# A change to a kernel

A Trainium2 kernel in Tile. Each change is traced through the code before it is run; then its result is given, and at the end why.

## The inputs

From the reference program:

~~~python
D_MODEL = 2048
BATCH = 1
SEQ = 256
DEPTH = 2
GRID_W = 64
CTX_LEN = 256
N_EVEN = (DEPTH + 1) // 2
N_ODD = DEPTH // 2
POOL_WINDOWS = (2, 4, 8, 16)
N_POOL = 4
POOL_W = D_MODEL // 2
POOL_GROUP = POOL_W // N_POOL
RWKV_W = D_MODEL // 2
RWKV_HEAD = 64
RWKV_HEADS = RWKV_W // RWKV_HEAD
LORA_W = 64
GN_EPS = 64e-5
ATT_HEADS = 16
HEAD_DIM = D_MODEL // ATT_HEADS
KV_HEADS = 4
GROUP = ATT_HEADS // KV_HEADS
ATT_W = ATT_HEADS * HEAD_DIM
KV_W = KV_HEADS * HEAD_DIM
AXIS_DIM = HEAD_DIM // 2
ROPE_THETA = 10000.0
Q_BLOCK = 128
EV_GATE_W = POOL_W + RWKV_W
EV_IN = POOL_W + 3 * RWKV_W + 4 * LORA_W + EV_GATE_W
EV_SPLITS = (POOL_W, POOL_W + RWKV_W, POOL_W + 2 * RWKV_W, POOL_W + 3 * RWKV_W,
             POOL_W + 3 * RWKV_W + 2 * LORA_W, POOL_W + 3 * RWKV_W + 4 * LORA_W)
OD_IN = ATT_W + 2 * KV_W + ATT_W
DEEPNORM_ALPHA = (2 * DEPTH) ** 0.25
DEEPNORM_BETA = (8 * DEPTH) ** -0.25
DEPTH_2 = 1
N_MEM = 256
D_MIX = D_MODEL
GROUP_W = D_MIX // 4
GLA_HEADS = 4
def setup_inputs(seed=0):
    out = dict(first_inputs(seed))
    for name, value in second_inputs(seed + 1).items():
        if name != "x":
            out[name + "_2"] = value
    return out
def setup_inputs(seed=0):
    import zlib
    import numpy as np
    out = dict(_drawn_inputs(seed))
    spreads = {}
    factors = {'c_ctx': 2.729,
     'mod_b': 8.0,
     'pool_scale': 8.0,
     'rw_mu_lora': 4.712,
     'rw_w2': 8.0,
     'rw_a0': 8.0,
     'rw_k_k': 8.0,
     'rw_k_a': 7.379,
     'rw_gn_g': 8.0,
     'rw_gn_b': 8.0,
     'q_norm_g': 8.0,
     'k_norm_g': 8.0,
     'gla_gk_b_2': 5.535,
     'gla_norm_g_2': 8.0,
     'hy_ffn_b1_2': 8.0,
     'hy_ffn_b2_2': 7.44,
     'hy_sin_freq_2': 8.0,
     'grp_norm_g_2': 4.238,
     'mem_norm_g_2': 8.0,
     'final_norm_g_2': 2.741}
    for name, (base, spread) in spreads.items():
        noise = np.random.default_rng([zlib.crc32(name.encode()), seed]).standard_normal(out[name].shape)
        drawn = base * np.exp(spread * noise) if base else spread * noise
        out[name] = __import__('jax').numpy.asarray(drawn.astype(out[name].dtype))
    for name, factor in factors.items():
        out[name] = (out[name] * factor).astype(out[name].dtype)
    return out
~~~

## The kernel

This version passes the check below. Parts that the changes do not touch are left out, as marked.

~~~python
import math
import numpy as np
import concourse.bass as bass
import concourse.tile as tile
from concourse import mybir
from concourse.bass import ds, ts
F32 = mybir.dt.float32
F32R = mybir.dt.float32r
F16 = mybir.dt.float16
BF16 = mybir.dt.bfloat16
AF = mybir.ActivationFunctionType
ALU = mybir.AluOpType
# ... lines 13 to 15 left out
MUL, ADD, SUB, MAX, MIN = ALU.mult, ALU.add, ALU.subtract, ALU.max, ALU.min
P = 128
# ... lines 18 to 20 left out
CH = 64
NCH = 8
# ... lines 23 to 116 left out
class _U:
    def __init__(u, p, d, raw, OUT):
        u.p, u.d, u.raw, u.OUT = p, d, raw, OUT
class _K:
# ... lines 121 to 123 left out
        s.tc, s.nc, s.I, s.O, s.dbg = tc, tc.nc, I, O, dbg
    def T(s, tag, shape, dt=F32, bufs=1):
        return s.pool.tile(list(shape), dt, tag=tag, name=tag, bufs=bufs)
    def PS(s, tag, shape=(128, 512), dt=F32):
        return s.psum.tile(list(shape), dt, tag=tag, name=tag, bufs=s.psb[tag])
    def dump(s, name, ap, view=lambda o: o):
        if s.dbg and name in s.O:
            s.nc.sync.dma_start(view(s.O[name]), ap)
    def wload(s, src, k, c):
        nc = s.nc
        raw = s.T("raw", [P, k, c], bufs=s.nraw)
# ... lines 135 to 142 left out
        for k0 in range(0, n, 8):
# ... lines 144 to 148 left out
    def formB(s, W, c0, toks, accs, nk=KT, sub=2):
# ... lines 150 to 160 left out
        nc, I = s.nc, s.I
# ... lines 162 to 235 left out
    def par(s, name, i, src=None):
        g, r = s.pcol[name]
        if src is None:
            return s.PT[:, g, r + i:r + i + 1]
        return src[:, r + i:r + i + 1]
    def mod_prep(s):
        nc, I = s.nc, s.I
# ... lines 243 to 245 left out
        th = s.T("cth", [32, 128])
        nc.scalar.activation(th, cr, AF.Tanh, scale=0.5)
        nc.vector.scalar_tensor_tensor(th, th, 1.0, cr, ADD, MUL)
        nc.vector.tensor_scalar(th, th, 0.5, None, MUL)
        ps = s.PS("sc")
        nc.tensor.transpose(ps[:, 0:32], th, s.ident[0:32, 0:32])
        s.S4 = s.T("S4", [P, 16, 4], F32R)
        for w in range(2):
            nc.scalar.copy(s.S4[:, :, w], ps[:, 16 * w:16 * w + 16])
            nc.vector.tensor_sub(s.S4[:, :, 2 + w], ps[:, 16 * w:16 * w + 16], s.S4[:, :, w].bitcast(F32))
        s.MOD = [s.T("MOD%d" % l, [P, 2, 16, 2]) for l in range(2)]
        s.gsc = [s.dpool.tile([2, 2048], F32, tag="g%d" % l, name="g%d" % l) for l in range(2)]
    def mod(s, l, j0, j1):
        nc, I = s.nc, s.I
        for j in range(j0, j1):
            acc = s.PS("acc")
            for kc in range(8):
                hi, lo = s.wload(I["mod_w"][l, kc * 256:(kc + 1) * 256, j * 512:(j + 1) * 512].rearrange("(k p) c -> p k c", p=P), 2, 512)
                for kk in range(2):
                    k = kc * 2 + kk
                    nc.tensor.matmul(acc[0:4], s.S4[:, k], hi[:, kk], start=k == 0, stop=False)
                    nc.tensor.matmul(acc[0:4], s.S4[:, k], lo[:, kk], start=False, stop=k == 15)
            r5 = s.T("pv0", [5, 512])
            nc.scalar.dma_start(r5[4:5], I["mod_b"][l:l + 1, j * 512:(j + 1) * 512])
            nc.vector.tensor_copy(r5[0:4], acc[0:4])
            ps = s.PS("sc")
            if j < 8:
                for q in range(4):
                    nc.tensor.matmul(ps[:, 2 * q:2 * q + 2], r5[:, q * 128:(q + 1) * 128], s.sel, start=True, stop=True)
                dst = s.MOD[l][:, j // 4, 4 * (j % 4):4 * (j % 4) + 4, :]
                src = ps[:, 0:8].rearrange("p (a b) -> p a b", b=2)
# ... lines 277 to 290 stand in the diff
            row, c = [], 0
            while c < 2048:
                tag, n = tags[pos]
                pos += 1
                xt = s.T(tag, [P, n])
                nc.sync.dma_start(xt, src[0, (t % 2) * 128:(t % 2) * 128 + 128, c:c + n])
                row += [xt[:, i * 128:(i + 1) * 128] for i in range(n // 128)]
                c += n
            toks.append(row)
        s.AH = s.T("AH", [P, 16, 512], F32R)
        s.AL = s.T("AL", [P, 16, 512], F32R)
        for k in range(16):
            ps = s.PS("sc")
            for t in range(4):
                nc.tensor.transpose(ps[:, t * 128:(t + 1) * 128], toks[t][k], s.ident)
            tmp = s.T("tb", [P, 512])
            for w in range(2):
                sl = slice(256, 512) if w == 0 else slice(0, 256)
                sh, sc = s.MOD[0][:, 0, k, w:w + 1], s.MOD[0][:, 1, k, w:w + 1]
                nc.vector.tensor_scalar(tmp[:, sl], ps[:, sl], sc, sh, MUL, ADD)
            nc.scalar.copy(s.AH[:, k], tmp)
            nc.vector.tensor_sub(s.AL[:, k], tmp, s.AH[:, k].bitcast(F32))
    def evac_pad(s, tag, acc):
        nc = s.nc
        t = s.T(tag, [P, 2, 258])
        nc.vector.memset(t[:, :, 0:1], 0.0)
        nc.vector.memset(t[:, :, 257:258], 0.0)
        nc.scalar.copy(t[:, :, 1:257], acc.rearrange("p (a b) -> p a b", a=2))
        return t
    def shift(s, out, raw, d, mu, om, rows=slice(0, 128)):
        nc = s.nc
        nb = raw[rows, :, 0:256] if d == 0 else raw[rows, :, 2:258]
        t = s.T("tb", [P, 2, 256])
        nc.scalar.activation(t[rows], nb, AF.Copy, scale=mu)
        nc.vector.scalar_tensor_tensor(out[rows].rearrange("p (a b) -> p a b", a=2), raw[rows, :, 1:257], om, t[rows], MUL, ADD)
    def l0_lora(s):
        nc, W = s.nc, s.I["ev_w_in"][0]
        tw = s.T("TW", [P, 2, 512])
        s.TW, s.TA = tw[:, 0], tw[:, 1]
        for w, out in ((0, s.TW), (1, s.TA)):
            acc = s.PS("acc")
            s.formA(W, 4096 + 128 * w, 128, s.AH, s.AL, acc)
            raw = s.evac_pad("r0", acc)
            for d in range(2):
                rows = slice(64 * d, 64 * d + 64)
                s.shift(out, raw, d, s.par("mul", w)[rows], s.par("mul", w, s.PM)[rows], rows)
        nc.scalar.activation(s.TW, s.TW, AF.Tanh)
# ... lines 338 to 359 stand in the diff
        inv = s.T("inv", [P, 256])
        nc.scalar.dma_start(inv, I["kinv"][g:g + 1, :].broadcast_to([P, 256]))
# ... lines 362 to 368 stand in the diff
            s.formA(I["ev_w_in"][0], 128 * f, 128, s.AH, s.AL, acc)
            u = s.T("pu", [P, 2, 256 + 2 * LP])
# ... lines 371 to 377 stand in the diff
                nc.vector.tensor_add(cur[:, :, 0:L - n], src[:, :, 0:L - n], src[:, :, n:L])
                n, L = 2 * n, L - n
            o = cur[:, :, LP - w // 2:LP - w // 2 + 256]
            nc.vector.tensor_tensor(o, o, inv[:, None, :].broadcast_to([P, 2, 256]), MUL)
# ... lines 382 to 398 stand in the diff
        NC, C = NCH, CH
        hs = s.hs
        v3 = lambda t: t.rearrange("p (c t) -> p c t", c=NC)
        R, K, V = s.T("rs", [P, 512]), s.T("ks", [P, 512]), s.T("vs", [P, 512])
        for n, (o, rw) in enumerate(zip((R, K, V), raw)):
            i = d * 24 + n * 8 + p
            s.shift(o, rw, d, s.par("mu", i), s.par("mu", i, s.PM))
        w2 = s.T("w2", [P, 2, 128])
# ... lines 407 to 413 stand in the diff
        nc.vector.tensor_scalar(L, L, 1.0, None, ADD)
        A = s.T("aa", [P, 512])
# ... lines 416 to 422 stand in the diff
        Wi = s.T("wi", [P, 512])
        if d == 0:
            nc.vector.memset(W65[:, :, 0:1], 1.0)
            Wc, Wp, We = W65[:, :, 1:65], W65[:, :, 0:64], W65[:, :, 64:65]
        else:
            nc.vector.memset(W65[:, :, 64:65], 1.0)
            Wc, Wp, We = W65[:, :, 0:64], W65[:, :, 1:65], W65[:, :, 0:1]
        nc.scalar.activation(Wc, v3(S2), AF.Exp, scale=-c2)
        nc.scalar.activation(Wi, S2, AF.Exp, scale=c2)
        KK = s.T("kk", [P, 512])
        nc.scalar.activation(KK, K, AF.Copy, scale=s.par("kk", p))
        sq = s.T("tb", [P, 512])
        nc.scalar.activation(sq, KK, AF.Square)
        ps = s.PS("sc")
        nc.tensor.matmul(ps, s.blk, sq, start=True, stop=True)
        rn = s.T("rn", [P, 512])
        nc.scalar.activation(rn, ps, AF.Sqrt, bias=s.eps[:, 0:1])
        nc.vector.reciprocal(rn, rn)
        nc.vector.tensor_tensor(KK, KK, rn, MUL)
        m = s.T("tb", [P, 512])
        nc.vector.tensor_scalar(m, A, s.par("ka", p, s.PH), s.par("ka", p, s.PHM), MUL, ADD)
        KP = s.T("kp", [P, 512])
        nc.vector.tensor_tensor(KP, K, m, MUL)
        rk = s.T("tb", [P, 512])
        nc.vector.scalar_tensor_tensor(rk, R, s.par("rk", p), KP, MUL, MUL)
        ps = s.PS("sc")
        nc.tensor.matmul(ps, s.blk, rk, start=True, stop=True)
        if d == 0:
            nc.vector.tensor_tensor(OUT, ps, V, MUL)
        else:
            t = s.T("tb", [P, 512])
            nc.vector.tensor_tensor(t, ps, V, MUL)
            nc.vector.tensor_tensor(OUT, OUT, t, ADD)
        STK = s.T("S8", [P, 2, NC, 2, C])
        BK = s.T("BK", [P, NC, 2, C])
        BH = s.T("BH", [P, NC, 2, C])
        for h in range(2):
            nc.vector.tensor_tensor(STK[hs[h], h, :, 0, :], v3(KK)[hs[h]], Wp[hs[h]], MUL)
            nc.vector.tensor_tensor(STK[hs[h], h, :, 1, :], v3(R)[hs[h]], Wc[hs[h]], MUL)
        nc.vector.scalar_tensor_tensor(KK, A, 1.0, KK, ADD, MUL)
        nc.vector.scalar_tensor_tensor(BK[:, :, 0, :], v3(KK), -0.5, v3(Wi), MUL, MUL)
# ... lines 464 to 470 stand in the diff
        hs, osd = s.hs, s.osd
        fl = lambda t: t.rearrange("p c a t -> p c (a t)")
        UV = s.T("UV", [P, 2, NC, C])
        ZV = s.T("ZV", [P, 2, NC, C])
        BT = s.T("BT", [P, 2, NC, C])
        for g in range(2):
            cs = slice(4 * g, 4 * g + 4)
            ps = s.PS("sc", (P, 4, 128))
            for c in range(4):
                nc.tensor.transpose(ps[:, c], fl(BH)[:, 4 * g + c], s.ident)
            nc.scalar.copy(BT[:, :, cs, :].rearrange("p h c k -> p c h k"), ps.rearrange("p c (h k) -> p c h k", h=2))
        ps = s.PS("sc", (P, 4, 128))
        for c in range(4):
            nc.tensor.transpose(ps[:, c], V[:, c * 128:(c + 1) * 128], s.ident)
        pv = ps.rearrange("p c (h v) -> p c h v", h=2)
        for q in range(2):
# ... lines 487 to 493 stand in the diff
            for g in range(2):
                cs = slice(4 * g, 4 * g + 4)
                ps = s.PS("sc", (P, 4, 128))
                for c in range(4):
                    cc = 4 * g + c
                    nc.tensor.matmul(ps[:, c], fl(BK)[hs[h], cc], STK[hs[h], h, cc].rearrange("p a t -> p (a t)"), start=True, stop=True)
                bc = lambda a: a[:, None, :].broadcast_to([64, 4, a.shape[1]])
                nc.vector.tensor_tensor(AT[hs[h], cs, :], ps[0:64, :, 0:64], bc(mk[0:64, 0:64]), MUL)
                nc.vector.tensor_tensor(STK[osd[h], h, cs].rearrange("p c a t -> p c (a t)"), ps[64:128], bc(mk[64:128]), MUL)
                nc.vector.tensor_tensor(AB[:, h, cs, :], ps[0:64, :, 64:128], bc(mk[0:64, 64:128]), MUL)
        u.UV, u.ZV, u.BT, u.AT, u.AB = UV, ZV, BT, AT, AB
    def wkv_inv(s, u):
        nc, d, AT = s.nc, u.d, u.AT
        NC, C = NCH, CH
        hs = s.hs
        AT16 = s.T("at16", [P, NC, C], F16)
        nc.scalar.copy(AT16, AT)
        T16, Y16 = s.T("t16", [P, NC, C], F16), s.T("y16", [P, NC, C], F16)
        X16 = s.T("x16", [P, NC, C], F16)
        b8 = lambda a: a[:, None, :].broadcast_to([P, NC, C])
        def units(ps, l, r):
            for h in range(2):
                for c in range(NC):
                    nc.tensor.matmul(ps[hs[h], c], l(hs[h], c), r(hs[h], c), start=True, stop=True)
        ps = s.PS("iv", (P, NC, C))
        units(ps, lambda q, c: AT16[q, c], lambda q, c: s.id16[q])
        nc.vector.tensor_tensor(T16, ps, b8(s.lv[d][0]), MUL)
# ... lines 521 to 527 stand in the diff
            nc.vector.tensor_tensor(X16, px, b8(s.lv[d][l]), MUL)
            pt = s.PS("iv", (P, NC, C))
            units(pt, lambda q, c: Y16[q, c], lambda q, c: X16[q, c])
            py = s.PS("iv", (P, NC, C))
            units(py, lambda q, c: X16[q, c], lambda q, c: Y16[q, c])
            nc.vector.tensor_tensor(T16 if l < 5 else T32, pt, T16, ADD)
            nc.vector.tensor_tensor(Y16 if l < 5 else Y32, py, Y16, ADD)
        for it in range(2):
            dt = F16 if it == 0 else BF16
            Yc = s.T("y16", [P, NC, C], dt)
            nc.scalar.copy(Yc, Y32)
            E = s.T("x16", [P, NC, C], dt)
            D = s.T("tb", [P, NC, C])
            nc.vector.tensor_tensor(D, b8(s.id64), T32, SUB)
            pe = s.PS("iv", (P, NC, C))
            units(pe, lambda q, c: AT[q, c], lambda q, c: T32[q, c])
            nc.vector.tensor_tensor(E, pe, D, ADD)
            py = s.PS("iv", (P, NC, C))
            units(py, lambda q, c: E[q, c], lambda q, c: Yc[q, c])
            if it == 0:
                pt = s.PS("iv", (P, NC, C))
                units(pt, lambda q, c: Yc[q, c], lambda q, c: E[q, c])
                nc.vector.tensor_tensor(T32, pt, T32, ADD)
            nc.vector.tensor_tensor(Y32, py, Y32, ADD)
        u.Y32 = Y32
    def wkv_chain(s, u):
        nc, d = s.nc, u.d
        C = CH
        hs = s.hs
        UV, ZV, BT, AB, STK, We, Y32 = u.UV, u.ZV, u.BT, u.AB, u.STK, u.We, u.Y32
        order = list(range(8)) if d == 0 else [3, 2, 1, 0, 7, 6, 5, 4]
        for h in range(2):
            nc.vector.memset(ZV[hs[h], h, order[0], :], 0.0)
        YB = s.PS("yb")
        for n, c in enumerate(order):
            pr = s.PS("ch")
            for h in range(2):
                nc.tensor.matmul(pr[hs[h], 0:64], STK[:, h, c, 0, :], ZV[:, h, c, :], start=True, stop=True)
            R1 = s.T("R1", [P, 64], bufs=2)
            nc.scalar.copy(R1, pr[:, 0:64])
            for h in range(2):
                nc.tensor.matmul(pr[hs[h], 64:128], Y32[hs[h], c], R1[hs[h]], start=True, stop=True)
            nc.scalar.copy(UV[0:64, 0, c, :], pr[0:64, 64:128])
            nc.vector.tensor_copy(UV[0:64, 1, c, :], pr[64:128, 64:128])
            if n < 7:
                for h in range(2):
                    nc.tensor.matmul(pr[hs[h], 192:256], BT[:, h, c, :], UV[:, h, c, :], start=True, stop=True)
                for h in range(2):
                    nc.vector.scalar_tensor_tensor(ZV[hs[h], h, order[n + 1], :], ZV[hs[h], h, c, :], We[hs[h], c], pr[hs[h], 192:256], MUL, ADD)
            for h in range(2):
                o = YB[hs[h], c * C:(c + 1) * C]
                nc.tensor.matmul(o, UV[0:64, h, c, :], AB[:, h, c, :], start=True, stop=False)
                nc.tensor.matmul(o, ZV[:, h, c, :], STK[:, h, c, 1, :], start=False, stop=True)
# ... lines 581 to 587 stand in the diff
        nc.tensor.matmul(ps, s.blk, YS, start=True, stop=True)
        nc.vector.scalar_tensor_tensor(YS, ps, -1.0 / 64, YS, MUL, ADD)
        sq = s.T("tb", [P, 512])
        nc.scalar.activation(sq, YS, AF.Square)
        ps = s.PS("sc")
        nc.tensor.matmul(ps, s.blk, sq, start=True, stop=True)
        rn = s.T("rn", [P, 512])
        nc.scalar.activation(rn, ps, AF.Sqrt, bias=s.eps[:, 1:2], scale=1.0 / 64)
        nc.vector.reciprocal(rn, rn)
        nc.vector.tensor_tensor(YS, YS, rn, MUL)
        nc.vector.tensor_scalar(YS, YS, s.par("gng", d * 8 + p), s.par("gnb", d * 8 + p), MUL, ADD)
# ... lines 599 to 626 stand in the diff
    def layer_norm_rows(s, pieces):
        nc = s.nc
        st = s.T("bn", [P, 4, 6], bufs=2)
        for n in range(4):
            nc.vector.bn_stats(st[:, n], pieces[n])
        mv = s.T("mv", [P, 3], bufs=2)
# ... lines 633 to 636 left out
    def affine_rows(s, l, rows):
        nc, I = s.nc, s.I
        for n in range(4):
            g, b = s.T("rn", [P, 512]), s.T("cat", [P, 512])
# ... lines 641 to 645 left out
    def toT(s, rows, dst, scale, bias):
        nc = s.nc
        for k in range(0, 16, 2):
            ps = s.PS("sc", (P, 2, 256))
            for kk in range(2):
                for t in range(2):
                    nc.tensor.transpose(ps[:, kk, t * 128:(t + 1) * 128], rows[t][(k + kk) // 4][:, ((k + kk) % 4) * 128:((k + kk) % 4 + 1) * 128], s.ident)
            if bias is None:
                for kk in range(2):
                    nc.scalar.activation(dst[:, 0, k + kk], ps[:, kk], AF.Copy, scale=scale(k + kk))
                    nc.vector.scalar_tensor_tensor(dst[:, 1, k + kk], ps[:, kk], scale(k + kk), dst[:, 0, k + kk].bitcast(F32), MUL, SUB)
            else:
                tmp = s.T("tb", [P, 2, 256])
                for kk in range(2):
                    nc.vector.tensor_scalar(tmp[:, kk], ps[:, kk], scale(k + kk), bias(k + kk), MUL, ADD)
                nc.scalar.copy(dst[:, 0, k:k + 2], tmp)
# ... lines 662 to 664 left out
    def split(s, dst, f, src):
        s.nc.scalar.copy(dst[:, 0, f], src)
        s.nc.vector.tensor_sub(dst[:, 1, f], src, dst[:, 0, f].bitcast(F32))
    def l0_out(s):
        nc, I = s.nc, s.I
# ... lines 670 to 676 stand in the diff
        Z = [[], [], [], []]
        for t, tags in enumerate(((("UV", 2), ("ZV", 2)), (("BT", 2), ("rs", 1), ("ks", 1)), (("S8", 4),), (("BK", 2), ("BH", 2)))):
            for tag, n in tags:
                z = s.T(tag, [P, n * 512])
                c = len(Z[t]) * 512
                src = I["ctx"] if t < 2 else I["x"]
                nc.sync.dma_start(z, src[0, (t % 2) * 128:(t % 2) * 128 + 128, c:c + n * 512])
                Z[t] += [z[:, i * 512:(i + 1) * 512] for i in range(n)]
# ... lines 685 to 691 stand in the diff
                tmp = s.T("tb", [P, 512])
                nc.vector.tensor_tensor(tmp, accs[t], gb[1 if t < 2 else 0], MUL)
                nc.vector.scalar_tensor_tensor(Z[t][n], Z[t][n], ALPHA, tmp, MUL, ADD)
        gb1 = s.T("gb1", [P, 2, 2, 16])
        g0, r0 = s.pcol["lng"]
        b0, q0 = s.pcol["lnb"]
        for w in range(2):
            sc, sh = s.MOD[1][:, 1, :, w], s.MOD[1][:, 0, :, w]
            nc.vector.tensor_tensor(gb1[:, w, 0], s.PT[:, g0, r0:r0 + 16], sc, MUL)
            nc.vector.tensor_tensor(gb1[:, w, 1], s.PT[:, b0, q0:q0 + 16], sc, MUL)
            nc.vector.tensor_tensor(gb1[:, w, 1], gb1[:, w, 1], sh, ADD)
# ... lines 703 to 710 left out
        for t in range(2):
            for n in range(4):
                s.dump("x1", s.X[t][n], lambda o: o[t * 128:(t + 1) * 128, n * 512:(n + 1) * 512])
    def rope_tables(s, g, tc, tsn):
        nc, I = s.nc, s.I
        C, S = s.T(tc, [P, 2, 128]), s.T(tsn, [P, 2, 128])
        nc.scalar.dma_start(C, I["krope"][0].rearrange("(t p) d -> p t d", p=P))
        nc.scalar.dma_start(S, I["krope"][1].rearrange("(t p) d -> p t d", p=P))
        gb, gsw = s.T("kp", [P, 128]), s.T("rn", [P, 2, 2, 32])
# ... lines 720 to 748 left out
    def l1(s):
        nc, I = s.nc, s.I
        W = I["od_w_in"][0]
# ... lines 752 to 758 left out
        s.formB(W, 2048, tk, accs)
        KTs = [s.T("UV", [P, 2, 512]), s.T("ZV", [P, 2, 512])]
        for t in range(4):
            r = s.head_rstd(accs[t])
            kn = s.T("kp", [P, 512])
            nc.vector.tensor_tensor(h4(kn), h4(accs[t]), r[:, :, None].broadcast_to([P, 4, 128]), MUL)
            kr = s.T("kk", [P, 512])
# ... lines 766 to 770 left out
            for h in range(4):
                nc.tensor.transpose(ps[:, h], kr[:, h * 128:(h + 1) * 128], s.ident)
            for h in range(2):
# ... lines 774 to 780 stand in the diff
        CAT = s.T("AL", [P, 2, 16, 256], F32R)
        for j in range(4):
            accs = [s.PS("acc"), s.PS("acc")]
            s.formB(W, 512 * j, tk, accs)
            qT = s.T("BT", [P, 4, 256])
            rq = []
            for t in range(2):
                r = s.head_rstd(accs[t])
                nc.vector.tensor_scalar(r, r, 128.0 ** -0.5, None, MUL)
                rq.append(r)
                qr = s.T("kk", [P, 512])
# ... lines 792 to 795 left out
                nc.scalar.copy(qT[:, :, t * 128:(t + 1) * 128], ps)
            for h in range(4):
                f = 4 * j + h
                acc = s.PS("acc")
                s.formA(W, 3072 + 128 * f, 128, s.HL[:, 0], s.HL[:, 1], acc[:, 0:256])
                sg = s.T("sg", [P, 256])
                th = s.T("cat", [P, 256])
                nc.scalar.activation(th, acc[:, 0:256], AF.Tanh, scale=0.5)
                nc.vector.scalar_tensor_tensor(sg, th, 1.0, acc[:, 0:256], ADD, MUL)
# ... lines 805 to 836 left out
    def proj_ln(s, W, CAT):
        nc = s.nc
        for n in range(4):
            accs = [s.PS("acc"), s.PS("acc")]
            s.formB(W, n * 512, s.toks(CAT), accs)
            gb = s.T("pv0", [P, 512])
# ... lines 843 to 850 left out
    def proj_add(s, W, CAT, nk=KT):
# ... lines 852 to 858 left out
    def rms_rows(s, rows):
        nc = s.nc
        out = []
        for t, pc in enumerate(rows):
            ss = s.T("sm4", [P, 4], bufs=4)
# ... lines 864 to 871 left out
    def rms_T(s, rows, par, i0, dst):
        nc = s.nc
        rs = s.rms_rows(rows)
# ... lines 875 to 885 left out
    def mem_kv(s):
        nc, I = s.nc, s.I
# ... lines 888 to 895 left out
        rs = s.rms_rows(rows)
# ... lines 897 to 903 left out
    def mem_k(s, f):
        nc = s.nc
        acc = s.PS("acc")
        s.formA(s.I["w_xkv_2"][0], 128 * f, 128, s.MT[:, 0], s.MT[:, 1], acc[:, 0:256])
        o = s.T("op", [P, 256], bufs=2)
        nc.scalar.copy(o, acc[:, 0:256])
        nc.scalar.dma_start(s.kTd[f], o)
# ... lines 911 to 931 left out
    def hy_filters(s):
        nc, I = s.nc, s.I
# ... lines 934 to 944 left out
        for l, (w, x, b) in enumerate(((w1[0:33], ft, 0), (w2, None, 1))):
            ps = s.PS("ch")
            nc.tensor.matmul(ps[0:64, 0:256], w, x if l == 0 else hh[0], start=True, stop=True)
            h = s.T("pu" if l == 0 else "pv0", [64, 256])
            nc.vector.tensor_scalar(h, ps[0:64, 0:256], pr[:, b:b + 1], pr[:, 2:3], ADD, MUL)
            s.sin(h, 64)
            hh.append(h)
        s.Fd = s.dpool.tile([2, 5, P, 512], F32, tag="Fd", name="Fd")
# ... lines 953 to 955 left out
        for o in range(2):
            hs = []
            for d, tag in ((0, "BT"), (1, "TW")):
                c0 = (2 * o + d) * 512
                w3 = s.T("sg", [64, 512])
                nc.scalar.dma_start(w3, I["hy_ffn_w3_2"][0, :, c0:c0 + 512])
                dc = s.T("cat", [P, 512])
# ... lines 963 to 965 left out
                for t in range(2):
                    wn = s.T("tb", [P, 512])
                    nc.scalar.activation(wn, dc, AF.Exp, scale=tm[:, t:t + 1])
# ... lines 969 to 971 left out
                hs.append(h)
            tiles = []
            for m in range(4):
                ps = s.PS("iv")
# ... lines 976 to 982 stand in the diff
            nc.scalar.copy(ap, tiles[0])
            nc.vector.tensor_copy(ap[0:1], tiles[2][0:1])
            nc.vector.memset(tiles[2][0:1], 0.0)
            for m, t in enumerate(tiles + [ap]):
                nc.scalar.dma_start(s.Fd[o, m], t)
    def conv3(s, out, pad, name, f, nf):
        nc = s.nc
        nc.scalar.activation(out, pad[:, 0:256], AF.Copy, scale=s.par(name, f))
        nc.vector.scalar_tensor_tensor(out, pad[:, 1:257], s.par(name, nf + f), out, MUL, ADD)
        nc.vector.scalar_tensor_tensor(out, pad[:, 2:258], s.par(name, 2 * nf + f), out, MUL, ADD)
    def colsA(s, c0, m=128):
        acc = s.PS("acc")
        s.formA(s.I["w_in_2"][0], c0, m, s.H[:, 0], s.H[:, 1], acc[0:m, 0:256])
        return acc[0:m, 0:256]
    def group_rms(s, Y, gname, gi, f0):
        nc = s.nc
        ps = s.PS("ch")
        for i in range(4):
            sq = s.T("cat", [P, 256])
# ... lines 1002 to 1006 left out
        for i in range(4):
            g = s.par(gname, gi + i)
            nc.scalar.activation(s.MIX[:, 0, f0 + i], Y[:, i], AF.Copy, scale=g)
            nc.vector.scalar_tensor_tensor(s.MIX[:, 1, f0 + i], Y[:, i], g, s.MIX[:, 0, f0 + i].bitcast(F32), MUL, SUB)
            s.dump("mix", s.MIX[:, 0, f0 + i].bitcast(F32), lambda o: o[f0 + i])
    def hyena(s):
        nc, I = s.nc, s.I
        outs = []
        for b, tag in enumerate(("UV", "ZV", "BT")):
            o = s.T(tag, [P, 4, 256])
            for i in range(4):
                acc = s.colsA(2080 + 512 * b + 128 * i)
                u = s.T("pu", [P, 258])
                nc.vector.memset(u[:, 0:1], 0.0)
                nc.vector.memset(u[:, 257:258], 0.0)
                nc.scalar.copy(u[:, 1:257], acc)
                s.conv3(o[:, i], u, "hcv", 4 * b + i, 12)
            outs.append(o)
# ... lines 1025 to 1028 left out
        for q, tag in enumerate(("kk", "kp")):
            di = s.T(tag, [P, 2, 256])
            nc.sync.dma_start(di, I["kidft"][q * 256:(q + 1) * 256].rearrange("(m p) t -> p m t", p=P))
# ... lines 1032 to 1038 stand in the diff
            zt = [s.T(tag, [P, 512]) for tag in ("wi", "aa")]
            for t in range(2):
                ps = s.PS("sc", (P, 4, 128))
                for i in range(4):
                    nc.tensor.transpose(ps[:, i], Z[:, i, t * 128:(t + 1) * 128], s.ident)
                nc.scalar.copy(zt[t], ps.rearrange("p i c -> p (i c)"))
            Yf = []
            for m in range(2):
# ... lines 1047 to 1052 left out
                yr, yi = s.T("r0" if m == 0 else "k0", [P, 512]), s.T("v0" if m == 0 else "w65", [P, 512])
                tmp = s.T("tb", [P, 512])
# ... lines 1055 to 1058 left out
                tmp = s.T("tb", [P, 512])
                nc.vector.tensor_tensor(tmp, zi, A2, MUL)
                nc.vector.tensor_tensor(yi, yi, tmp, ADD)
                Yf.append((yr, yi))
# ... lines 1063 to 1071 left out
        nc, I = s.nc, s.I
# ... lines 1073 to 1109 left out
    def gla(s):
        nc, I = s.nc, s.I
        hs = [slice(0, 64), slice(64, 128)]
        acc = s.colsA(1536, 32)
        lr = s.T("pu", [32, 256])
        nc.scalar.copy(lr, acc)
        gw = s.T("pw", [32, 2, 256])
# ... lines 1117 to 1119 left out
        Q, K = s.T("r0", [P, 2, 256]), s.T("k0", [P, 2, 256])
        for t in range(2):
# ... lines 1122 to 1124 left out
            nc.scalar.copy(K[:, t], acc)
        accs = [s.PS("acc"), s.PS("acc")]
        s.formB(I["w_in_2"][0], 512, s.toks(s.H), accs)
        V = [s.T(tag, [P, 512]) for tag in ("rs", "ks")]
        for t in range(2):
            nc.scalar.copy(V[t], accs[t])
        SG = s.T("BT", [P, 4, 256])
        for h in range(4):
            acc = s.colsA(1024 + 128 * h)
            th = s.T("cat", [P, 256])
            nc.scalar.activation(th, acc, AF.Tanh, scale=0.5)
            nc.vector.scalar_tensor_tensor(SG[:, h], th, 1.0, acc, ADD, MUL)
# ... lines 1137 to 1143 stand in the diff
                ps = s.PS("ch")
                nc.tensor.matmul(ps[:, 0:256], gw[:, d, t * 128:(t + 1) * 128], lr, start=True, stop=True)
                z = s.T("wi", [P, 256])
                nc.vector.tensor_scalar(z, ps[:, 0:256], s.par("gkb", 2 * d + t), None, ADD)
                e = s.T("aa", [P, 256])
                nc.scalar.activation(e, z, AF.Abs)
                nc.scalar.activation(e, e, AF.Exp, scale=-1.0)
# ... lines 1151 to 1153 left out
                b = s.T("kk", [P, 256])
# ... lines 1155 to 1160 left out
                qe = s.T(qe_tags[d, t], [P, 2, 256])
                nc.scalar.activation(qe[:, 0], b, AF.Exp)
                nc.vector.tensor_tensor(qe[:, 0], qe[:, 0], Q[:, t], MUL)
                x = s.T("tb", [P, 256])
                nc.vector.tensor_tensor(r4(x), b4, bc(ref), SUB)
                qh, kh = s.T("kp", [P, 2, 256]), None
                nc.scalar.activation(qh[:, 0], x, AF.Exp)
                nc.scalar.activation(qh[:, 1], x, AF.Exp, scale=-1.0)
                nc.vector.tensor_tensor(qh[:, 0], qh[:, 0], Q[:, t], MUL)
                nc.vector.tensor_tensor(qh[:, 1], qh[:, 1], K[:, t], MUL)
                x = s.T("tb", [P, 256])
# ... lines 1172 to 1178 left out
                nc.scalar.copy(kT, ps[:, :, 0:128])
                dk = s.T("sm4", [P, 4], bufs=4)
                nc.scalar.activation(dk, last.rearrange("p c o -> p (c o)"), AF.Exp)
                mk = s.m2[d][:, 64:128] if d == 0 else s.m2[d][:, 0:64]
                for h in range(2):
# ... lines 1184 to 1186 left out
                        nc.tensor.matmul(ps[hs[c % 2], c // 2, 0:64], qh[hs[h], 1, cs], qh[hs[h], 0, cs], start=True, stop=True)
                    for q in range(2):
                        dst = PTm[hs[q], 2 * t + h, :, q * 64:(q + 1) * 64]
# ... lines 1190 to 1196 stand in the diff
                    pu = s.PS("yb")
                    for h in range(2):
                        rows = hs[c % 2]
                        nc.tensor.matmul(pu[hs[h], 0:128], kT[rows, c // 2, h * 64:(h + 1) * 64], V[c // 2][rows, (2 * t + h) * 128:(2 * t + h + 1) * 128], start=True, stop=True)
                    if n == 0:
                        nc.vector.tensor_copy(SS[:, 0], pu[:, 0:128])
                    else:
                        nc.vector.scalar_tensor_tensor(SS[:, n], SS[:, n - 1], dk[:, c:c + 1], pu[:, 0:128], MUL, ADD)
                QE[d, t], ST[d, t] = qe, SS
        O = s.T("UV", [P, 4, 256])
        for hd in range(4):
            t, h = hd // 2, hd % 2
            po = s.PS("ch")
            for m in range(2):
                nc.tensor.matmul(po[:, m * 128:(m + 1) * 128], V[m][:, hd * 128:(hd + 1) * 128], PTm[:, hd, m, :], start=True, stop=False)
                lst = []
                for c in (2 * m, 2 * m + 1):
                    if c > 0:
                        lst.append((0, c, c - 1))
                    if c < 3:
                        lst.append((1, c, 2 - c))
                for n, (d, c, i) in enumerate(lst):
                    cs = slice(c * 64, (c + 1) * 64)
                    nc.tensor.matmul(po[:, cs], ST[d, t][hs[h], i, :], QE[d, t][hs[h], 0, cs], start=False, stop=n == len(lst) - 1)
            nc.scalar.copy(O[:, hd], po[:, 0:256])
        for hd in range(4):
            sq = s.T("cat", [P, 256])
# ... lines 1224 to 1233 left out
    def cross(s):
        nc, I = s.nc, s.I
        CAT = s.T("AL", [P, 2, 16, 256], F32R)
        for h in range(4):
            q = s.T("UV", [P, 4, 256])
            for i in range(4):
                acc = s.PS("acc")
                s.formA(I["w_xq_2"][0], (4 * h + i) * 128, 128, s.H[:, 0], s.H[:, 1], acc[:, 0:256])
                nc.scalar.copy(q[:, i], acc[:, 0:256])
# ... lines 1243 to 1246 left out
            PTt = s.T("w65", [P, 2, 256])
            for t in range(2):
# ... lines 1249 to 1255 left out
                nc.scalar.copy(PTt[:, :, t * 128:(t + 1) * 128], pt[:, :, 0:128])
            for i in range(4):
# ... lines 1258 to 1261 left out
                nc.scalar.copy(CAT[:, 0, f], po[:, 0:256])
                nc.vector.tensor_sub(CAT[:, 1, f], po[:, 0:256], CAT[:, 0, f].bitcast(F32))
        s.proj_add(I["w_xo_2"][0], CAT)
    def swiglu(s):
# ... lines 1266 to 1272 stand in the diff
                break
            tl = s.T(tag, [P, n, 2, 256], F32R, bufs=2 if tag == "op" else 1)
            hid += [tl[:, i] for i in range(n)]
        for f in range(44):
            ag, au = s.PS("acc"), s.PS("iv")
            s.formA(W, 128 * f, 128, s.H[:, 0], s.H[:, 1], ag[:, 0:256])
            s.formA(W, 5632 + 128 * f, 128, s.H[:, 0], s.H[:, 1], au[:, 0:256])
            th = s.T("cat", [P, 256])
            nc.scalar.activation(th, ag[:, 0:256], AF.Tanh, scale=0.5)
            nc.vector.scalar_tensor_tensor(th, th, 1.0, ag[:, 0:256], ADD, MUL)
            hh = s.T("tb", [P, 256])
            nc.vector.scalar_tensor_tensor(hh, th, 0.5, au[:, 0:256], MUL, MUL)
            nc.scalar.copy(hid[f][:, 0], hh)
# ... lines 1286 to 1288 left out
    def block2(s):
        nc, I = s.nc, s.I
# ... lines 1291 to 1307 left out
        rs = s.rms_rows(s.X)
        for n in range(4):
            g = s.T("cat", [P, 512])
            nc.sync.dma_start(g, I["final_norm_g_2"][n * 512:(n + 1) * 512].rearrange("(o f) -> o f", o=1).broadcast_to([P, 512]))
            for t in range(2):
                nc.vector.scalar_tensor_tensor(s.X[t][n], s.X[t][n], rs[t], g, MUL, MUL)
                nc.sync.dma_start(s.O["out"][0, t * 128:(t + 1) * 128, n * 512:(n + 1) * 512], s.X[t][n])
    def xdump(s, name):
        for t in range(2):
            for n in range(4):
                s.dump(name, s.X[t][n], lambda o: o[t * 128:(t + 1) * 128, n * 512:(n + 1) * 512])
# ... lines 1319 to 1341 stand in the diff
        s.block2()
_INS = list(_SHAPES)
def kernel(**inputs):
# ... lines 1345 to 1349 left out
    I = {n: nc.dram_tensor(n, a.shape, F32, kind="ExternalInput").ap() for n, a in arrays.items()}
# ... lines 1351 to 1355 left out
~~~

## The check

Each version is built for the chip and then run in the instruction-level simulator with its race detector on. The run must end, and the outputs must be finite and agree with the reference within bounds. A version can fail by a data race, a semaphore race, a deadlock, NaN or inf, wrong values, a read of memory that it has not written, or a refusal by the build. The simulator fills memory that was never written with NaN and refuses most reads of bytes that still belong to an earlier tile. Tile gives a tile its slot at its first write; tiles of one tag take their slots in the order in which the code first writes them, while other ready work may be reordered; a deadlock over slots is found when the kernel is built. The race detector takes semaphore waits and drains, with what follows from them, as order. Queue order serves between TensorE's matmuls and transposes, except in the row-tile case below; on another engine it does not order a compute instruction's write after an earlier compute instruction's read, whatever the distance. It also counts as data races, when nothing orders them, two engines on one PSUM bank and 32-partition quadrant, reads included; two matmuls from different row tiles of one tiling mode into one bank and quadrant; and two Pool instructions in which different Q7 cores both read or both write the same 16 partitions, the cores being counted from each operand's start partition. A wait on an engine's compute instruction covers its earlier compute instructions. Most reads of SBUF or PSUM bytes last written under another tensor's name are refused, padding included.

## Change 1, to the kernel above

~~~diff
--- before.py
+++ after.py
@@ -277,14 +277,14 @@
                 nc.vector.tensor_scalar(dst, src, 1.0 if j >= 4 else 0.0, None, ADD)
             else:
                 nc.tensor.matmul(ps[0:2], s.sel, r5, start=True, stop=True)
-                gr = s.T("pv1", [2, 512])
+                gr = s.T("pu", [2, 512])
                 nc.vector.tensor_copy(gr, ps[0:2])
                 nc.scalar.dma_start(s.gsc[l][:, (j - 8) * 512:(j - 7) * 512], gr)
     def l0_h(s):
         nc, I = s.nc, s.I
         toks = []
         tags = [("S8", 2048), ("BK", 1024), ("BH", 1024), ("UV", 1024), ("ZV", 1024)]
-        tags += [(t, 512) for t in ("r0", "k0", "v0", "rs", "ks", "vs", "sl", "ss")]
+        tags += [(t, 512) for t in ("r0", "k0", "v0", "rs", "ks", "vs", "AT", "ss")]
         pos = 0
         for t in range(4):
             src = I["ctx"] if t < 2 else I["x"]
@@ -338,22 +338,40 @@
         s.dump("TW", s.TW)
         s.dump("TA", s.TA)
     def l0_rkv(s, p):
-        W = s.I["ev_w_in"][0]
-        out = []
-        for w, tag in enumerate(("r0", "k0", "v0")):
+        nc, W = s.nc, s.I["ev_w_in"][0]
+        for w in range(3):
             acc = s.PS("acc")
             s.formA(W, 1024 * (w + 1) + 128 * p, 128, s.AH, s.AL, acc)
-            out.append(s.evac_pad(tag, acc))
+            o = s.T("ev", [P, 512], bufs=2)
+            nc.scalar.copy(o, acc)
+            nc.scalar.dma_start(s.rkvT[p][w], o)
+    def l0_raw(s, p):
+        nc, out = s.nc, []
+        for w, tag in enumerate(("r0", "k0", "v0")):
+            t = s.T(tag, [P, 2, 258])
+            nc.vector.memset(t[:, :, 0:1], 0.0)
+            nc.vector.memset(t[:, :, 257:258], 0.0)
+            nc.sync.dma_start(t[:, :, 1:257], s.rkvT[p][w].rearrange("p (a b) -> p a b", a=2))
+            out.append(t)
         return out
     def silu_gate(s, f):
         nc = s.nc
         acc = s.PS("acc")
         s.formA(s.I["ev_w_in"][0], 4352 + 128 * f, 128, s.AH, s.AL, acc)
-        sg = s.T("sg", [P, 512], bufs=1)
-        th = s.T("tb", [P, 512])
+        sg = s.T("ev", [P, 512], bufs=2)
+        th = s.T("tg", [P, 512])
         nc.scalar.activation(th, acc, AF.Tanh, scale=0.5)
         nc.vector.scalar_tensor_tensor(sg, th, 1.0, acc, ADD, MUL)
-        return sg
+        nc.scalar.dma_start(s.sgT[f], sg)
+    def cat_out(s, f, src, scale):
+        nc = s.nc
+        sg = s.T("sg", [P, 512])
+        nc.sync.dma_start(sg, s.sgT[f])
+        if scale is not None:
+            nc.vector.tensor_scalar(src, src, scale, None, MUL)
+        nc.vector.scalar_tensor_tensor(sg, src, 0.5, sg, MUL, MUL)
+        nc.scalar.dma_start(s.catT[f], sg)
+        s.dump("cat", sg, lambda o: o[f])
     def l0_pool(s, g):
         nc, I = s.nc, s.I
         w = 2 << g
@@ -362,7 +380,7 @@
         pw = s.T("pw", [P, 2, 256])
         nc.scalar.dma_start(pw, I["pool_w"][0, g].rearrange("(k p) c -> p k c", p=P))
         pooled = []
-        LP = 16
+        LP = 8
         for h in range(2):
             f = 2 * g + h
             acc = s.PS("acc")
@@ -371,7 +389,7 @@
             nc.vector.memset(u[:, :, 0:LP], 0.0)
             nc.vector.memset(u[:, :, LP + 256:], 0.0)
             nc.scalar.copy(u[:, :, LP:LP + 256], acc.rearrange("p (a b) -> p a b", a=2))
-            cur = s.T("pv%d" % h, [P, 2, 256 + 2 * LP])
+            cur = s.T(("pv0", "cat")[h], [P, 2, 256 + 2 * LP])
             n, L = 1, 256 + 2 * LP
             while n < w:
                 src = u if n == 1 else cur
@@ -382,17 +400,12 @@
             nc.vector.tensor_sub(o, o, u[:, :, LP:LP + 256])
             pooled.append(o)
         for h in range(2):
-            f = 2 * g + h
             ps = s.PS("sc")
             for k in range(2):
                 nc.tensor.matmul(ps.rearrange("p (a b) -> p a b", a=2), pw[:, k, h * 128:(h + 1) * 128], pooled[k], start=k == 0, stop=k == 1)
-            sg = s.silu_gate(f)
-            t = s.T("tb", [P, 512])
-            nc.vector.tensor_scalar(t, ps, s.par("ps", f), 0.5, MUL, MUL)
-            cat = s.T("cat", [P, 512])
-            nc.vector.tensor_tensor(cat, t, sg, MUL)
-            nc.scalar.dma_start(s.catT[f], cat)
-            s.dump("cat", cat, lambda o: o[f])
+            t = s.T("tg", [P, 512])
+            nc.scalar.copy(t, ps)
+            s.cat_out(2 * g + h, t, s.par("ps", 2 * g + h))
     def wkv_prep(s, u):
         nc, I, p, d, raw, OUT = s.nc, s.I, u.p, u.d, u.raw, u.OUT
         c2 = 0.5 * CDEC
@@ -407,7 +420,7 @@
         r = slice(64 * d, 64 * d + 64)
         nc.scalar.dma_start(w2[r, 0], I["rw_w2"][0, d, :, p * 128:(p + 1) * 128])
         nc.scalar.dma_start(w2[r, 1], I["rw_a2"][0, d, :, p * 128:(p + 1) * 128])
-        L = s.T("sl", [P, 512])
+        L = s.T("ss", [P, 512])
         ps = s.PS("sc")
         nc.tensor.matmul(ps, w2[r, 0], s.TW[r], start=True, stop=True)
         nc.scalar.activation(L, ps, AF.Tanh, bias=s.par("w0", d * 8 + p, s.PH), scale=0.5)
@@ -416,7 +429,7 @@
         ps = s.PS("sc")
         nc.tensor.matmul(ps, w2[r, 1], s.TA[r], start=True, stop=True)
         nc.scalar.activation(A, ps, AF.Tanh, bias=s.par("a0", d * 8 + p, s.PH), scale=0.5)
-        S2 = s.T("ss", [P, 512])
+        S2 = L
         rv = (lambda t: t) if d == 0 else (lambda t: t[:, ::-1])
         nc.vector.tensor_tensor_scan(rv(S2), s.rm, rv(L), 0.0, MUL, ADD)
         W65 = s.T("w65", [P, NC, 65])
@@ -464,7 +477,9 @@
         nc.vector.tensor_tensor(BK[:, :, 1, :], v3(KP), v3(Wi), MUL)
         fl = lambda t: t.rearrange("p c a t -> p c (a t)")
         nc.vector.tensor_tensor(fl(BH), fl(BK), We.broadcast_to([P, NC, 2 * C]), MUL)
-        u.STK, u.BK, u.BH, u.We, u.V = STK, BK, BH, We, V
+        u.We = s.T("We", [P, NC, 1], bufs=2)
+        nc.vector.tensor_copy(u.We, We)
+        u.STK, u.BK, u.BH, u.V = STK, BK, BH, V
     def wkv_score(s, u):
         nc, d, STK, BK, BH, V = s.nc, u.d, u.STK, u.BK, u.BH, u.V
         NC, C = NCH, CH
@@ -487,7 +502,7 @@
             nc.scalar.copy(UV[64:128, :, q::2, :].rearrange("p h c v -> p c h v"), pv[hs[q]])
             for h in range(2):
                 nc.scalar.copy(ZV[osd[h], h, q::2, :], pv[hs[q], :, h])
-        AT = s.T("kk", [P, NC, C])
+        AT = s.T("AT", [P, NC, C])
         AB = s.T("BH", [64, 2, NC, C])
         mk = s.m2[d]
         for h in range(2):
@@ -521,7 +536,7 @@
         nc.vector.tensor_tensor(T16, T16, b8(s.id16), ADD)
         nc.vector.tensor_tensor(Y16, AT16, b8(s.lvT[d]), MUL)
         nc.vector.tensor_tensor(Y16, Y16, b8(s.id16), ADD)
-        T32, Y32 = s.T("wi", [P, NC, C]), s.T("aa", [P, NC, C])
+        T32, Y32 = s.T("T32", [P, NC, C]), s.T("Y32", [P, NC, C])
         for l in range(1, 6):
             px = s.PS("iv", (P, NC, C))
             units(px, lambda q, c: AT16[q, c], lambda q, c: T16[q, c])
@@ -581,7 +596,7 @@
         u.YB = YB
     def wkv_read(s, u):
         nc, p, d, OUT, YB = s.nc, u.p, u.d, u.OUT, u.YB
-        YS = s.T("ss", [P, 512])
+        YS = s.T("YS", [P, 512])
         nc.scalar.copy(YS, YB)
         s.dump("wkvy%d" % d, YS, lambda o: o[p])
         ps = s.PS("sc")
@@ -599,28 +614,42 @@
         nc.vector.tensor_tensor(OUT, OUT, YS, ADD)
     def l0(s):
         nc = s.nc
-        s.catT = s.dpool.tile([16, P, 512], F32, tag="catT", name="catT")
+        dt = lambda n, sh: s.dpool.tile(sh, F32, tag=n, name=n)
+        s.catT, s.sgT = [[dt("%s%d" % (n, f), [P, 512]) for f in range(16)] for n in ("catT", "sgT")]
+        s.rkvT = [[dt("rkv%d_%d" % (p, w), [P, 512]) for w in range(3)] for p in range(8)]
+        fill = [lambda p=p: s.l0_rkv(p) for p in range(1, 8)]
+        gate = [lambda f=f: s.silu_gate(f) for f in list(range(8, 16)) + list(range(8))]
+        pool = [lambda g=g: s.l0_pool(g) for g in range(4)]
+        mod = [lambda j=j: s.mod(0, j, j + 1) for j in range(8, 12)] + [lambda j=j: s.mod(1, j, j + 1) for j in range(12)]
+        rest = []
+        for i in range(16):
+            rest += gate[i:i + 1] + mod[i:i + 1]
+            if i % 4 == 3:
+                rest.append(lambda i=i: s.l0_pool(i // 4))
         s.l0_lora()
-        raw = s.l0_rkv(0)
-        for p in range(8):
-            OUT = s.T("op", [P, 512], bufs=2)
-            for d in range(2):
-                u = _U(p, d, raw, OUT)
-                s.wkv_prep(u)
-                s.wkv_score(u)
-                s.wkv_inv(u)
-                s.wkv_chain(u)
-                s.wkv_read(u)
-            sg = s.silu_gate(8 + p)
-            s.dump("ro", OUT, lambda o: o[p])
-            cat = s.T("cat", [P, 512])
-            nc.vector.scalar_tensor_tensor(cat, OUT, 0.5, sg, MUL, MUL)
-            nc.scalar.dma_start(s.catT[8 + p], cat)
-            s.dump("cat", cat, lambda o: o[8 + p])
-            if p < 7:
-                raw = s.l0_rkv(p + 1)
-            if p % 2 == 1:
-                s.l0_pool(p // 2)
+        s.l0_rkv(0)
+        units = [(p, d) for p in range(8) for d in range(2)]
+        def prep(n):
+            p, d = units[n]
+            if d == 0:
+                s.raw, s.OUT = s.l0_raw(p), s.T("op", [P, 512], bufs=2)
+            u = _U(p, d, s.raw, s.OUT)
+            s.wkv_prep(u)
+            return u
+        cur = prep(0)
+        for n, (p, d) in enumerate(units):
+            s.wkv_score(cur)
+            s.wkv_inv(cur)
+            s.wkv_chain(cur)
+            s.wkv_read(cur)
+            if d == 1:
+                s.cat_out(8 + p, cur.OUT, None)
+            if n % 2 == 0 and fill:
+                fill.pop(0)()
+            for _ in range((len(rest) + 15 - n) // (16 - n)):
+                rest.pop(0)()
+            if n < 15:
+                cur = prep(n + 1)
     def rstd(s, out, src, eps, scale):
         s.nc.scalar.activation(out, src, AF.Sqrt, bias=s.eps[0:src.shape[0], eps:eps + 1], scale=scale)
         s.nc.vector.reciprocal(out, out)
@@ -670,7 +699,8 @@
         AH, AL = s.T("AH", [P, 16, 512], F32R), s.T("AL", [P, 16, 512], F32R)
         for k in range(0, 16, 2):
             raw = s.T("raw", [P, 2, 512], bufs=s.nraw)
-            nc.sync.dma_start(raw, s.catT[k:k + 2].rearrange("k p c -> p k c"))
+            for q in range(2):
+                nc.sync.dma_start(raw[:, q], s.catT[k + q])
             nc.scalar.copy(AH[:, k:k + 2], raw)
             nc.vector.tensor_sub(AL[:, k:k + 2], raw, AH[:, k:k + 2].bitcast(F32))
         tk = [(lambda k, t=t: (AH[:, k, t * 128:(t + 1) * 128], AL[:, k, t * 128:(t + 1) * 128])) for t in range(4)]
@@ -685,7 +715,7 @@
         for n in range(4):
             accs = [s.PS("acc"), s.PS("acc"), s.PS("iv"), s.PS("iv")]
             s.formB(I["ev_w_out"][0], n * 512, tk, accs)
-            gb = [s.T("pv%d" % w, [P, 512]) for w in range(2)]
+            gb = [s.T(("pv0", "pu")[w], [P, 512]) for w in range(2)]
             for w in range(2):
                 nc.scalar.dma_start(gb[w], s.gsc[0][w:w + 1, n * 512:(n + 1) * 512].broadcast_to([P, 512]))
             for t in range(4):
@@ -774,7 +804,7 @@
                 nc.scalar.copy(KTs[h][:, :, t * 128:(t + 1) * 128], ps[:, 2 * h:2 * h + 2])
         accs = [s.PS("acc"), s.PS("acc"), s.PS("iv"), s.PS("iv")]
         s.formB(W, 2560, tk, accs)
-        V = [s.T(tag, [P, 512]) for tag in ("rs", "ks", "vs", "sl")]
+        V = [s.T(tag, [P, 512]) for tag in ("rs", "ks", "vs", "AT")]
         for t in range(4):
             nc.scalar.copy(V[t], accs[t])
         tk = s.toks(s.HL)
@@ -976,7 +1006,7 @@
                 for i in range(4):
                     d, t = i // 2, i % 2
                     nc.tensor.matmul(ps, D[d][:, t, m * 128:(m + 1) * 128], hs[d][:, t], start=i == 0, stop=i == 3)
-                ft_ = s.T(("rs", "ks", "vs", "sl")[m], [P, 512])
+                ft_ = s.T(("rs", "ks", "vs", "AT")[m], [P, 512])
                 nc.scalar.copy(ft_, ps)
                 tiles.append(ft_)
             ap = s.T("ss", [P, 512])
@@ -1032,7 +1062,7 @@
             Di += [di[:, 0], di[:, 1]]
         for o in range(2):
             F = []
-            for m, tag in enumerate(("rs", "ks", "vs", "sl", "ss")):
+            for m, tag in enumerate(("rs", "ks", "vs", "AT", "ss")):
                 ft = s.T(tag, [P, 512])
                 nc.sync.dma_start(ft, s.Fd[o, m])
                 F.append(ft)
@@ -1137,7 +1167,7 @@
         PTm = s.T("ZV", [P, 4, 2, 128])
         nc.vector.memset(PTm, 0.0)
         QE, ST = {}, {}
-        qe_tags = {(0, 0): "vs", (0, 1): "sl", (1, 0): "ss", (1, 1): "w65"}
+        qe_tags = {(0, 0): "vs", (0, 1): "AT", (1, 0): "ss", (1, 1): "w65"}
         for d in range(2):
             rv = (lambda a: a) if d == 0 else (lambda a: a[:, ::-1])
             for t in range(2):
@@ -1190,7 +1220,7 @@
                         m_ = s.T("cat", [P, 2, 64])
                         nc.vector.tensor_tensor(m_[hs[q]], ps[hs[q], :, 0:64], mk[hs[q], None, :].broadcast_to([64, 2, 64]), MUL)
                         nc.vector.tensor_tensor(dst, dst, m_[hs[q]], ADD)
-                SS = s.T(("v0", "sg", "pv0", "pv1")[2 * d + t], [P, 3, 128])
+                SS = s.T(("v0", "sg", "pv0", "T32")[2 * d + t], [P, 3, 128])
                 order = [0, 1, 2, 3] if d == 0 else [3, 2, 1, 0]
                 for n in range(3):
                     c = order[n]
@@ -1266,7 +1296,7 @@
         nc, I = s.nc, s.I
         W = I["w_gate_up_2"][0]
         slots = [("AL", 16), ("UV", 2), ("ZV", 2), ("BT", 2), ("TW", 2)]
-        slots += [(t, 1) for t in ("r0", "k0", "v0", "rs", "ks", "vs", "sl", "ss", "w65", "wi", "aa", "kk", "kp", "pu", "pv0", "pv1", "sg", "pw", "op", "op")]
+        slots += [(t, 1) for t in ("r0", "k0", "v0", "rs", "ks", "vs", "AT", "ss", "w65", "wi", "aa", "kk", "kp", "pu", "pv0", "T32", "sg", "pw", "op", "op")]
         hid = []
         for tag, n in slots:
             if len(hid) >= 44:
@@ -1319,23 +1349,20 @@
 def build(tc, I, O, dbg=False, upto=99):
     nc = tc.nc
     s = _K(tc, I, O, dbg)
-    s.nraw = 4
+    s.nraw = 3
     s.psb = {"acc": 2, "sc": 2, "iv": 2, "ch": 1, "yb": 1}
     with tc.tile_pool(name="sb", bufs=1) as s.pool, tc.tile_pool(name="ps", bufs=1, space=PSUM) as s.psum, \
             tc.tile_pool(name="dr", bufs=1, space=DRAM) as s.dpool:
         s.setup()
         s.mod_prep()
+        s.mod(0, 0, 8)
+        s.l0_h()
+        s.l0()
         s.mem_kv()
-        for j in range(8):
-            s.mod(0, j, j + 1)
-            s.mem_k(2 * j)
-            s.mem_k(2 * j + 1)
+        for j in range(16):
+            s.mem_k(j)
         for n in range(4):
             s.mem_v(n)
-        s.l0_h()
-        s.l0()
-        s.mod(0, 8, 12)
-        s.mod(1, 0, 12)
         s.hy_filters()
         s.l0_out()
         s.l1()
~~~

### Trace

1. Hunks in order.
 - `mod`: `gr` moves from tag `pv1` to `pu`. `l0_h`: tag `sl` becomes `AT`.
 - `l0_rkv` stores evacuated columns in DRAM tiles `rkvT[p][w]` through `ev` (2 slots). `l0_raw` loads them back into `r0`, `k0`, `v0`.
 - `silu_gate` writes DRAM `sgT[f]` through `ev` and `tg`. `cat_out` loads `sgT[f]` into `sg` and stores `catT[f]`.
 - `l0_pool`: `LP` 16 to 8, `cur` on `pv0`/`cat`, output through `tg` and `cat_out`.
 - `wkv_prep`: `L` on `ss`, scan in place, `We` copied to its own tag. `AT`, `T32`, `Y32`, `YS` get their own tags.
 - `l0`: DRAM tiles split per f; work queued in `fill` and `rest`; `prep(n + 1)` follows unit n.
 - `l0_out`: two loads per `raw`; `gb[1]` on `pu`.
 - `l1`, `hy_filters`, `hyena`, `gla`, `swiglu`: `sl` to `AT`, `pv1` to `T32`.
 - `build`: `nraw` 3; `mem_kv`, `mem_k`, `mem_v` after `l0`; the remaining `mod` calls inside `l0`.

2. `mod`: `gr` of 2 x 512 fp32 is 2048 B in `pu`. The largest `pu` tile is [P, 2, 272], 2176 B. Its life is one copy and one store, and `mod` is called only between pool calls, so no `pu` tile is live across it. Closed.

3. `l0_rkv`/`l0_raw`: can `rkvT[p]` be loaded before it is stored? `s.l0_rkv(0)` precedes `prep(0)`. `fill` pops at n = 0, 2, ..., 12 and gives p = 1, ..., 7. `prep(n + 1)` with p = 1 is called at the end of n = 1, after the pop at n = 0. For p = 7 the pop is at n = 12 and the prep at the end of n = 13. Each load follows its store. The two pad columns are memset and 1:257 is loaded, so all 258 columns are written. Closed.

4. `LP = 8`, width 272. For w = 16: L goes 272, 271, 269, 265, 257, and the slice is `LP - w // 2 = 0` to 256, within 257. For w = 2: L ends at 271 and the slice is 7 to 263. The window start in `u` is LP + i - w/2 as before. Pooled tiles `pv0` and `cat` are both held through the matmuls, and `cat_out` takes only `sg`. Closed.

5. Gate values: who writes `sgT[f]` before `cat_out` reads it? For the rwkv half, `s.cat_out(8 + p, cur.OUT, None)` runs at n = 2p + 1. The gates are `list(range(8, 16)) + list(range(8))`, so list index i gives f = 8 + i for i < 8, and f = i - 8 for i from 8 on.
 `rest` gets `gate[i]`, `mod[i]` and, after i = 3, 7, 11, 15, `l0_pool(i // 4)`. `mod` has 4 + 12 = 16 entries, so `rest` has 16 + 16 + 4 = 36. Gate i is at position 2i + i//4.
 Pops: n = 0: 51//16 = 3; n = 1: 47//15 = 3; n = 2: 43//14 = 3; n = 3: 39//13 = 3; n = 4: 35//12 = 2; n = 5: 32//11 = 2; n = 6: 29//10 = 2; n = 7: 26//9 = 2.
 For p = 0 gate 0 is popped at n = 0, before n = 1. For p = 3 gate 3 (position 6) is popped at n = 2, before n = 7. For p = 7 gate 7 (position 15) is popped at n = 5, before n = 15. The rwkv half closes.

6. The pool half: `l0_pool(g)` calls `s.cat_out(2 * g + h, ...)`, whose first access is `nc.sync.dma_start(sg, s.sgT[f])` with f = 2g + h.
 `l0_pool(0)` is at position 8, popped as the last of n = 2 (positions 6, 7, 8). It reads `sgT[0]` and `sgT[1]`. The only writer is `nc.scalar.dma_start(s.sgT[f], sg)` in `silu_gate(f)`. `silu_gate(0)` is gate index 8, position 18, popped at n = 7. By n = 2 the written gates are f = 8, 9, 10, 11 only.
 `l0_pool(1)` (after i = 7) reads f = 2, 3, which come at i = 10, 11. `l0_pool(2)` (after i = 11) reads f = 4, 5, which come at i = 12, 13. Only `l0_pool(3)` reads f = 6, 7 after their gates at i = 14, 15.

7. Could something else write `sgT[0]` earlier, or could scheduling turn the order round? The list named `pool`, which would have placed the calls otherwise, is never used. Each `sgT[f]` is a separate DRAM tile with its own tag, so no earlier tile's bytes stand there under that name. Tile tracks dependencies in code order, so the later `silu_gate(0)` store is a write after the read and is held behind it. The load therefore finds bytes that were never written: a tile with no first write behind it, NaN by the simulator's fill. The fault is present on every schedule.

8. `wkv_prep`: `S2 = L` scans in place. The output and the second input are the same pattern, reversed together for d = 1, so each element is read at the position where it is written. The Trainium skill warns about partial overlap in the 2-port modes, and this overlap is exact. `u.We` copies the 8 end columns from `w65` into [P, 8, 1], two slots, read by unit n before `prep(n + 2)`. Closed.

9. Slots across `prep(n + 1)`: `kk`, `wi`, `aa`, `ss` are last used inside prep; `AT`, `T32`, `Y32`, `YS` within the unit. `OUT` on `op` has two slots and is read in `cat_out` before the next p is prepared. No tile is used after the next one of its tag is written beyond its slots. `r0`, `k0`, `v0` are held from d = 0 to d = 1, and none of `mod`, `silu_gate`, `l0_rkv`, `l0_pool` takes those tags in its printed lines. No deadlock shows.

10. Space: added are `ev` 4096, `tg`, `AT`, `T32`, `Y32`, `YS` 2048 each, `We` 64. Removed are `sl` 2048, `pv1` 2304 and one `raw` slot. The total cannot be formed because `setup` is left out.

11. `build`: `mem_kv` after `l0` has most lines left out, so its tags cannot be followed. `mod(0, 0, 8)` still precedes `l0_h`, and `gsc[0]` and all of `mod(1)` are finished by n = 15, before `l0_out`. The `T32` and `AT` renames hold 1536 or 2048 B each and fit.

12. Weighing: the certain fault is step 6, where three of the four pool groups load gate tiles whose store comes later in code order. It is first met in unit n = 2, at `sgT[0]`. NaN downstream would be a consequence of that read. A refusal for space or an ordering stop in the builder is possible but not shown by the printed lines. The forecast is a read of memory never written.

Verdict before the run: it reads memory that it has not written, or goes out of bounds (chance of passing: 3 in 100).

### Result

The version produced NaN or inf.

~~~text
NonfiniteError: sgT0_1065 has 65536 nan elements, 100%
~~~

## Trying a fix

Step 6: `sgT0_1065` is the tile `sgT0`, and its 65536 NaN elements are all 128 x 512 of it, loaded before `silu_gate(0)` stores. The repair interleaves the two halves of `gate`, so every pool group and every rwkv unit follows its gates.

~~~diff
--- before.py
+++ after.py
@@ -619,5 +619,5 @@
         s.rkvT = [[dt("rkv%d_%d" % (p, w), [P, 512]) for w in range(3)] for p in range(8)]
         fill = [lambda p=p: s.l0_rkv(p) for p in range(1, 8)]
-        gate = [lambda f=f: s.silu_gate(f) for f in list(range(8, 16)) + list(range(8))]
+        gate = [lambda f=f: s.silu_gate(f) for q in range(8) for f in (8 + q, q)]
         pool = [lambda g=g: s.l0_pool(g) for g in range(4)]
         mod = [lambda j=j: s.mod(0, j, j + 1) for j in range(8, 12)] + [lambda j=j: s.mod(1, j, j + 1) for j in range(12)]
~~~

Gate 2g + 1 now has index 4g + 3, just before `l0_pool(g)`. Gate 8 + p has position 4p + p//2: pops at n = 0, 1, 3, 4, 7, 9, 11, 13, against reads at n = 1, 3, ..., 15, so each comes first. Queue length and tile sizes stay, so space does not grow. What remains is a fault that the NaN hid, perhaps in the moved `mem_kv`, whose lines are left out. Chance of passing: 84 in 100.

The patched version passed the check.

The pass confirms that the order of the gates was the fault, and the check found no second one behind the NaN; the forecast's doubt about `mem_kv`, whose lines are left out, did not come true. The patched version was not run on a chip. It cures the fault by moving stores ahead of their loads. It gives up only the order with the rwkv gates first: gate 15 now pops two units before its read.

## Why change 1 failed

Tile takes dependencies from the order of the code, so a load placed before its only store gets the earlier contents. Before the change `l0_pool` called `silu_gate(f)` itself and used the tile that it returned, so producer and consumer could not part. By the code a chip would meet the fault too, multiplying six pooled blocks by whatever the DRAM held; not run.

The trace in hindsight. The forecast was right in its cause: step 6 decided it, and step 7 foresaw the NaN fill. The run reported the early read as NaN, which step 12 had placed "downstream".

Step 2 is false in "`mod` is called only between pool calls": `build` also calls `s.mod(0, 0, 8)` before `l0_h`, and several calls precede the first pool. Those with j < 8 allocate no `gr`, and its conclusion stands.

Step 10's lists are incomplete: by the printed lines `cat` also grows from 2048 to 2176 B, and `pu` and `pv0` shrink from 2304 to 2176 B each.

Steps 10 and 11 left space and `mem_kv` open because of left-out lines. The patched version has the same tiles and the same `build`, so its pass settles space and deadlock for it.

To carry over. When straight-line work is split into queues of closures that pass data through tiles, number the queue entries and check, for every tile, that its store comes before its first load in the order in which the calls are made.
